# A change to a kernel

A Trainium2 kernel in Tile. Each change is traced through the code before it is run; then its result is given, and at the end why.

## The inputs

From the reference program:

~~~python
D_MODEL = 1024
BATCH = 1
SEQ = 512
DEPTH = 2
MLA_HEADS = 8
MLA_Q_LORA = 256
MLA_KV_LORA = 128
MLA_NOPE = 64
MLA_ROPE = 32
MLA_V = 64
MLA_WIDTH = MLA_HEADS * MLA_V
DIFF_HEADS = 4
DIFF_HEAD_DIM = 64
DIFF_WIDTH = DIFF_HEADS * 2 * DIFF_HEAD_DIM
DIFF_ROT = DIFF_HEAD_DIM // 4
ROPE_THETA = 500000.0
Q_BLOCK = 128
DEEPNORM_ALPHA = (2 * DEPTH) ** 0.25
DEEPNORM_BETA = (8 * DEPTH) ** -0.25
LN_EPS = 1e-5
RMS_EPS = 1e-6
IN_SPLITS = (MLA_Q_LORA, MLA_KV_LORA, MLA_ROPE, MLA_WIDTH,
             DIFF_WIDTH, DIFF_WIDTH, DIFF_WIDTH, DIFF_WIDTH, 2 * D_MODEL)
IN_COLS = sum(IN_SPLITS)
kernel_name = "hybrid_mla_diffattn_gated_deepnorm"
_drawn_inputs = setup_inputs
def setup_inputs(seed: int = 0) -> dict:
    key = jax.random.key(seed)
    ks = jax.random.split(key, 16)
    f32 = jnp.float32
    def nrm(k, shape, scale):
        return jax.random.normal(k, shape, f32) * scale
    return {
        "x": jax.random.normal(ks[0], (BATCH, SEQ, D_MODEL), f32),
        "w_in": nrm(ks[1], (DEPTH, D_MODEL, IN_COLS), D_MODEL ** -0.5),
        "g_q": 1.0 + nrm(ks[2], (DEPTH, MLA_Q_LORA), 0.02),
        "w_q_up": nrm(ks[3], (DEPTH, MLA_Q_LORA, MLA_HEADS * (MLA_NOPE + MLA_ROPE)), MLA_Q_LORA ** -0.5),
        "g_kv": 1.0 + nrm(ks[4], (DEPTH, MLA_KV_LORA), 0.02),
        "w_kv_up": nrm(ks[5], (DEPTH, MLA_KV_LORA, MLA_HEADS * (MLA_NOPE + MLA_V)), MLA_KV_LORA ** -0.5),
        "diff_lambda": nrm(ks[6], (DEPTH, 4, DIFF_HEAD_DIM), 0.1),
        "g_diff": 1.0 + nrm(ks[7], (DEPTH, 2 * DIFF_HEAD_DIM), 0.02),
        "w_branch_a": nrm(ks[8], (DEPTH, MLA_WIDTH, D_MODEL), MLA_WIDTH ** -0.5),
        "w_branch_b": nrm(ks[9], (DEPTH, DIFF_WIDTH, D_MODEL), DIFF_WIDTH ** -0.5),
        "b_merge": nrm(ks[10], (DEPTH, 2 * D_MODEL), 0.02),
        "w_out": nrm(ks[11], (DEPTH, D_MODEL, D_MODEL), D_MODEL ** -0.5 * DEEPNORM_BETA),
        "ln_gamma": 1.0 + nrm(ks[12], (DEPTH, D_MODEL), 0.02),
        "ln_beta": nrm(ks[13], (DEPTH, D_MODEL), 0.02),
    }
def setup_inputs(seed=0):
    import zlib
    import numpy as np
    out = dict(_drawn_inputs(seed))
    spreads = {}
    factors = {'g_q': 8.0,
     'w_q_up': 3.677,
     'g_kv': 8.0,
     'w_kv_up': 3.32,
     'diff_lambda': 3.052,
     'g_diff': 8.0,
     'w_branch_a': 3.306,
     'b_merge': 8.0}
    for name, (base, spread) in spreads.items():
        noise = np.random.default_rng([zlib.crc32(name.encode()), seed]).standard_normal(out[name].shape)
        drawn = base * np.exp(spread * noise) if base else spread * noise
        out[name] = __import__('jax').numpy.asarray(drawn.astype(out[name].dtype))
    for name, factor in factors.items():
        out[name] = (out[name] * factor).astype(out[name].dtype)
    return out
~~~

## The kernel

This version passes the check below.

~~~python
import math
from contextlib import ExitStack
import numpy as np
import concourse.bass as bass
import concourse.tile as tile
from concourse import mybir
from concourse.masks import make_identity
from concourse._compat import with_exitstack
F32 = mybir.dt.float32
F32R = mybir.dt.float32r
AF = mybir.ActivationFunctionType
ALU = mybir.AluOpType
AX = mybir.AxisListType
DEPTH = 2
DM = 1024
SEQ = 512
P = 128
NT = SEQ // P
KC = DM // P
EPS_RMS = 1e-6
EPS_DIFF = 1e-5
EPS_LN = 1e-5
ALPHA = (2 * DEPTH) ** 0.25
LAM_INIT = [0.8 - 0.6 * math.exp(-0.3 * l) for l in range(DEPTH)]
O_CQ, O_CKV, O_KR, O_GA, O_QD, O_KD, O_VD, O_GB, O_GT = (
    0, 256, 384, 416, 928, 1440, 1952, 2464, 2976)
SLOTS = (
    ["cq0", "cq1", "ckv", "kr", "ga0", "kvup", "qup0", "qup1"]
    + ["qd0", "kd0", "ga1", "qd1", "kd1", "ga2", "ga3"]
    + ["vd0", "gb0", "gtA0", "brA0", "gtA1", "vd1", "gb1", "qd2", "kd2", "gtA2", "brA1", "gtA3"]
    + ["vd2", "gb2", "qd3", "kd3", "gtA4", "brA2", "gtA5", "vd3", "gb3", "gtA6", "brA3", "gtA7"]
    + ["gtB0", "gtB1", "brB0", "gtB2", "gtB3", "brB1", "gtB4", "gtB5", "brB2", "gtB6", "gtB7", "brB3"]
    + [f"o{n}{k}" for n in range(4) for k in range(2)]
)
NS = len(SLOTS)
C_BM, C_GQ, C_GKV, C_GD, C_DL, NPRM = 0, 16, 18, 19, 20, 276
@with_exitstack
def hybrid_trunk(ctx: ExitStack, tc: tile.TileContext, x, xT, wts, prm, gb, tab, out):
    nc = tc.nc
    PSUM = bass.MemoryType.PSUM
    cst = ctx.enter_context(tc.tile_pool(name="cst", bufs=1))
    sb = ctx.enter_context(tc.tile_pool(name="sb", bufs=1))
    ps = ctx.enter_context(tc.tile_pool(name="ps", bufs=1, space=PSUM))
    dram = ctx.enter_context(tc.tile_pool(name="dram", bufs=1, space=bass.MemoryType.DRAM))
    uid = [0]
    def nm(s):
        uid[0] += 1
        return f"{s}_{uid[0]}"
    BUFS = dict(wr=2, wl=3, wh=4, qm=16, vs=8, lat=8, kv=4, y=8, tmp=4, p=8, pt=4, g=2)
    def t2(tag, dt=F32, w=512):
        return sb.tile([P, w], dt, tag=tag, name=nm(tag), bufs=BUFS[tag])
    def small(w, tag="sm", bufs=10):
        return sb.tile([P, w], F32, tag=f"{tag}{w}", name=nm(tag), bufs=bufs)
    PB = dict(acc=3, sc=2, tr=2, pv=1)
    def pt_(tag):
        return ps.tile([P, 512], F32, tag=tag, name=nm("ps" + tag), bufs=PB[tag])
    def fr(ap):
        return ap.bitcast(F32)
    ident = cst.tile([P, P], F32, name="ident")
    make_identity(nc, ident)
    ones = cst.tile([P, 1], F32, name="ones")
    nc.vector.memset(ones, 1.0)
    mhalf = cst.tile([P, 8], F32, name="mhalf")
    nc.vector.memset(mhalf, -0.5)
    xH = cst.tile([P, KC, SEQ], F32R, name="xH")
    xL = cst.tile([P, KC, SEQ], F32R, name="xL")
    tabs = cst.tile([P, 5, SEQ], F32, name="tabs")
    M_E, M_O, T_KR, T_COS, T_SIN = (tabs[:, i, :] for i in range(5))
    prms = cst.tile([P, DEPTH, NPRM], F32, name="prms")
    def load(src):
        raw = t2("wr", F32, 1024)
        nc.sync.dma_start(raw, src)
        return raw
    def slot(l, name):
        raw = load(wts[l, SLOTS.index(name)])
        hi, lo = t2("wh", F32R, 1024), t2("wl", F32R, 1024)
        nc.scalar.copy(hi, raw)
        nc.gpsimd.tensor_tensor(lo, raw, fr(hi), ALU.subtract)
        return hi, lo
    for i in range(KC // 2):
        raw = load(xT[:, i * 1024:(i + 1) * 1024])
        h = xH[:, 2 * i:2 * i + 2, :].rearrange("p a b -> p (a b)")
        nc.scalar.copy(h, raw)
        nc.vector.tensor_tensor(xL[:, 2 * i:2 * i + 2, :].rearrange("p a b -> p (a b)"),
                                raw, fr(h), ALU.subtract)
    nc.sync.dma_start(prms, prm)
    nc.sync.dma_start(tabs, tab)
    def mm3(o, lh, ll, rh, rl, start, stop):
        nc.tensor.matmul(o, lhsT=lh, rhs=rh, start=start, stop=False)
        nc.tensor.matmul(o, lhsT=lh, rhs=rl, start=False, stop=False)
        nc.tensor.matmul(o, lhsT=ll, rhs=rh, start=False, stop=stop)
    def proj(l, name, tag="acc"):
        hi, lo = slot(l, name)
        acc = pt_(tag)
        for k in range(KC):
            mm3(acc, hi[:, k * P:(k + 1) * P], lo[:, k * P:(k + 1) * P],
                xH[:, k, :], xL[:, k, :], k == 0, k == KC - 1)
        return acc
    def bcast(col):
        b = pt_("tr")
        for t in range(NT):
            nc.tensor.transpose(b[:, t * P:(t + 1) * P], col[:, t:t + 1].broadcast_to([P, P]), ident)
        return b
    def silu2(acc):
        th = t2("tmp")
        nc.scalar.activation(th, acc, AF.Tanh, scale=0.5)
        g = t2("g")
        nc.vector.scalar_tensor_tensor(g, th, 1.0, acc, ALU.add, ALU.mult)
        return g
    def split(full, tag, scale=None):
        h, lo = t2(tag, F32R), t2(tag, F32R)
        if scale is None:
            nc.scalar.copy(h, full)
            nc.vector.tensor_tensor(lo, full, fr(h), ALU.subtract)
        else:
            nc.scalar.mul(h, full, scale)
            nc.vector.scalar_tensor_tensor(lo, full, scale, fr(h), ALU.mult, ALU.subtract)
        return h, lo
    def soft(S, sums):
        m = small(1)
        nc.vector.tensor_reduce(m, S, axis=AX.X, op=ALU.max, negate=True)
        p = t2("p")
        nc.scalar.activation(p, S, AF.Exp, bias=m, scale=1.0, accum_out=sums)
        return p
    def keyT(pts, c):
        b = pt_("tr")
        for t in range(NT):
            nc.tensor.transpose(b[:, t * P:(t + 1) * P], pts[t][:, c * P:(c + 1) * P], ident)
        h, lo = t2("pt", F32R), t2("pt", F32R)
        nc.scalar.copy(h, b)
        nc.vector.tensor_tensor(lo, b, fr(h), ALU.subtract)
        return h, lo
    def layer(l):
        pr = prms[:, l, :]
        x1 = None
        prod = small(128, "dl", 1)
        dl = pr[:, C_DL:C_DL + 256].rearrange("p (a b c) -> p a b c", a=2, b=2)
        nc.vector.tensor_tensor(prod.rearrange("p (a c) -> p a c", a=2), dl[:, :, 0, :], dl[:, :, 1, :], ALU.mult)
        ex = small(2)
        nc.vector.tensor_reduce(ex, prod.rearrange("p (a c) -> p a c", a=2), axis=AX.X, op=ALU.add)
        nc.scalar.activation(ex, ex, AF.Exp)
        nlam = small(1, "nl", 2)
        nc.vector.scalar_tensor_tensor(nlam, ex[:, 1:2], -LAM_INIT[l], ex[:, 0:1], ALU.add, ALU.subtract)
        gsc = small(1, "gs", 2)
        nc.vector.tensor_scalar(gsc, pr[:, C_GD:C_GD + 1], 0.5 * (1.0 - LAM_INIT[l]), None, ALU.mult)
        bh = small(16, "bh", 2)
        nc.vector.tensor_scalar(bh, pr[:, C_BM:C_BM + 16], 0.5, None, ALU.mult)
        cg, sq = [], []
        for j, name in enumerate(("cq0", "cq1", "ckv")):
            acc = proj(l, name)
            c = t2("qm")
            col = C_GQ + j
            nc.scalar.activation(c, acc, AF.Copy, scale=pr[:, col:col + 1])
            s = t2("tmp")
            nc.scalar.activation(s, acc, AF.Square)
            cg.append(c)
            sq.append(s)
        acc = proj(l, "kr")
        krt = t2("tmp")
        nc.vector.tensor_tensor(krt, acc, T_KR, ALU.mult)
        ss = pt_("tr")
        for t in range(NT):
            tk = slice(t * P, (t + 1) * P)
            nc.tensor.matmul(ss[:, t:t + 1], lhsT=sq[0][:, tk], rhs=ones, start=True, stop=False)
            nc.tensor.matmul(ss[:, t:t + 1], lhsT=sq[1][:, tk], rhs=ones, start=False, stop=True)
            nc.tensor.matmul(ss[:, 4 + t:5 + t], lhsT=sq[2][:, tk], rhs=ones, start=True, stop=True)
        ms = small(8)
        nc.vector.tensor_scalar(ms[:, 0:4], ss[:, 0:4], 1.0 / 256, EPS_RMS, ALU.mult, ALU.add)
        nc.vector.tensor_scalar(ms[:, 4:8], ss[:, 4:8], 1.0 / 128, EPS_RMS, ALU.mult, ALU.add)
        rs = small(8)
        nc.gpsimd.tensor_tensor(rs, ms, mhalf, ALU.pow)
        bq = bcast(rs[:, 0:4])
        lat = []
        for j in range(2):
            nc.vector.tensor_tensor(cg[j], cg[j], bq, ALU.mult)
        bk = bcast(rs[:, 4:8])
        nc.vector.tensor_tensor(cg[2], cg[2], bk, ALU.mult)
        for j in (2, 0, 1):
            lat.append(split(cg[j], "lat"))
        ckv, cq = lat[0], lat[1:]
        KE = t2("kv", F32R), t2("kv", F32R)
        KO = t2("kv", F32R), t2("kv", F32R)
        krs = t2("tmp")
        nc.scalar.copy(krs[0:64], krt[64:128])
        nc.vector.tensor_tensor(krt[0:64], krt[0:64], krs[0:64], ALU.add)
        nc.scalar.copy(KO[0][0:64], krt[0:64])
        nc.vector.tensor_tensor(KO[1][0:64], krt[0:64], fr(KO[0][0:64]), ALU.subtract)
        for i in range(2):
            nc.scalar.copy(KE[i][64:128], fr(KO[i][0:64]))
        gate_acc = {}
        def gateA(c):
            gate_acc[c] = silu2(proj(l, f"ga{c}"))
        gateA(0)
        kvh, kvl = slot(l, "kvup")
        VS = []
        for t in range(NT):
            acc = pt_("acc")
            tk = slice(t * P, (t + 1) * P)
            mm3(acc, ckv[0][:, tk], ckv[1][:, tk], kvh[:, 512:1024], kvl[:, 512:1024], True, True)
            av = acc.rearrange("p (c e d) -> p c e d", e=2, d=64)
            for half in range(2):
                v = t2("vs", F32R)
                vv = v.rearrange("p (c e s d) -> p c e s d", e=2, s=2, d=64)
                a = av[:, 2 * half:2 * half + 2]
                for e in range(2):
                    nc.scalar.copy(vv[:, :, e, e, :], a[:, :, e, :])
                    nc.vector.tensor_tensor(vv[:, :, e, 1 - e, :], a[:, :, e, :], fr(vv[:, :, e, e, :]), ALU.subtract)
                VS.append(v)
        def keys(c):
            acc = pt_("acc")
            ck = slice(c * P, (c + 1) * P)
            mm3(acc, kvh[:, ck], kvl[:, ck], ckv[0], ckv[1], True, True)
            for e, K in enumerate((KE, KO)):
                r = slice(64 * e, 64 * e + 64)
                nc.scalar.copy(K[0][r], acc[r])
                nc.vector.tensor_tensor(K[1][r], acc[r], fr(K[0][r]), ALU.subtract)
        qup = [None, None]
        def query(h):
            if h % 4 == 0:
                qup[h // 4] = slot(l, f"qup{h // 4}")
            qh, ql = qup[h // 4]
            acc = pt_("acc")
            for k in range(2):
                o = ((h % 4) * 2 + k) * P
                mm3(acc, qh[:, o:o + P], ql[:, o:o + P], cq[k][0], cq[k][1], k == 0, k == 1)
            f = t2("tmp")
            nc.vector.tensor_tensor(f, acc, M_O if h % 2 else M_E, ALU.mult)
            return split(f, "qm")
        yA, yB, opair = [], [], [None, None]
        def mla_head(h, q):
            c, e = h // 2, h % 2
            KH, KL = KO if e else KE
            if e == 0:
                opair[0] = t2("tmp")
                opair[1] = small(8)
            sums = opair[1].rearrange("p (t e) -> p t e", e=2)
            pts = []
            for t in range(NT):
                S = pt_("sc")
                tk = slice(t * P, (t + 1) * P)
                mm3(S, q[0][:, tk], q[1][:, tk], KH, KL, True, True)
                pts.append(soft(S, sums[:, t, e:e + 1]))
            pv = pt_("pv")
            for kc in range(NT):
                ph, pl = keyT(pts, kc)
                v = VS[2 * kc + h // 4][:, (h % 4) * P:(h % 4 + 1) * P]
                nc.tensor.matmul(pv, lhsT=v, rhs=ph, start=kc == 0, stop=False)
                nc.tensor.matmul(pv, lhsT=v, rhs=pl, start=False, stop=kc == NT - 1)
            o = opair[0]
            a, b = slice(64 * e, 64 * e + 64), slice(64 - 64 * e, 128 - 64 * e)
            lo = t2("tmp")
            nc.scalar.copy(lo[a], pv[b])
            nc.vector.tensor_tensor(o[a], pv[a], lo[a], ALU.add)
            if e == 1:
                r = small(8)
                nc.vector.reciprocal(r, opair[1])
                rx = t2("tmp")
                nc.vector.tensor_scalar(rx.rearrange("p (a b) -> p a b", a=8),
                                        r.unsqueeze(2).broadcast_to([P, 8, 64]), 0.5, None, ALU.mult)
                b = pt_("tr")
                for t in range(NT):
                    nc.tensor.transpose(b[:, t * P:(t + 1) * P], rx[:, t * P:(t + 1) * P], ident)
                g = gate_acc.pop(c)
                nc.vector.tensor_tensor(g, g, b, ALU.mult)
                nc.gpsimd.tensor_tensor(o, o, g, ALU.mult)
                yA.append(split(o, "y"))
        mask = list(range(8, 16)) + list(range(8)) + list(range(16, 32))
        def rotary(acc):
            s = t2("tmp")
            nc.vector.stream_shuffle(s, acc, mask)
            nc.gpsimd.tensor_tensor(s, s, T_SIN, ALU.mult)
            f = t2("tmp")
            nc.vector.tensor_tensor(f, acc, T_COS, ALU.mult)
            nc.vector.tensor_tensor(f, f, s, ALU.add)
            return f
        A, B = slice(0, 64), slice(64, 128)
        def diff_q(h):
            f = rotary(proj(l, f"qd{h}"))
            TA, TB = t2("qm", F32R), t2("qm", F32R)
            nc.scalar.mul(TA[A], f[A], 0.125)
            nc.scalar.mul(TB[B], f[B], 0.125)
            nc.vector.scalar_tensor_tensor(TA[B], f[A], 0.125, fr(TA[A]), ALU.mult, ALU.subtract)
            nc.vector.scalar_tensor_tensor(TB[A], f[B], 0.125, fr(TB[B]), ALU.mult, ALU.subtract)
            return TA, TB
        def diff_k(h):
            f = rotary(proj(l, f"kd{h}"))
            KA, KB, KL = (t2("qm", F32R) for _ in range(3))
            nc.scalar.copy(KA[A], f[A])
            nc.scalar.copy(KB[B], f[B])
            nc.scalar.copy(KA[B], fr(KA[A]))
            nc.scalar.copy(KB[A], fr(KB[B]))
            nc.vector.tensor_tensor(KL[A], f[A], fr(KA[A]), ALU.subtract)
            nc.vector.tensor_tensor(KL[B], f[B], fr(KB[B]), ALU.subtract)
            return KA, KB, KL
        def diff_v(h):
            acc = proj(l, f"vd{h}")
            f = t2("tmp")
            nc.scalar.copy(f, acc)
            b = pt_("tr")
            for t in range(NT):
                nc.tensor.transpose(b[:, t * P:(t + 1) * P], f[:, t * P:(t + 1) * P], ident)
            h_, l_ = t2("kv", F32R), t2("kv", F32R)
            nc.scalar.copy(h_, b)
            nc.vector.tensor_tensor(l_, b, fr(h_), ALU.subtract)
            return h_, l_
        def diff_head(h, q, k, v, g):
            TA, TB = q
            KA, KB, KL = k
            s1, s2 = small(4), small(4)
            pts = []
            for t in range(NT):
                tk = slice(t * P, (t + 1) * P)
                S = pt_("sc")
                nc.tensor.matmul(S, lhsT=TA[:, tk], rhs=KA, start=True, stop=False)
                nc.tensor.matmul(S, lhsT=TA[A, tk], rhs=KL[A], start=False, stop=True)
                p1 = soft(S, s1[:, t:t + 1])
                S = pt_("sc")
                nc.tensor.matmul(S, lhsT=TB[:, tk], rhs=KB, start=True, stop=False)
                nc.tensor.matmul(S, lhsT=TB[B, tk], rhs=KL[B], start=False, stop=True)
                p2 = soft(S, s2[:, t:t + 1])
                cf = small(1)
                nc.vector.reciprocal(cf, s2[:, t:t + 1])
                nc.vector.scalar_tensor_tensor(cf, cf, nlam, s1[:, t:t + 1], ALU.mult, ALU.mult)
                nc.vector.scalar_tensor_tensor(p1, p2, cf, p1, ALU.mult, ALU.add)
                pts.append(p1)
            pv = pt_("pv")
            for kc in range(NT):
                ph, pl = keyT(pts, kc)
                kk = slice(kc * P, (kc + 1) * P)
                mm3(pv, v[0][:, kk], v[1][:, kk], ph, pl, kc == 0, kc == NT - 1)
            sq = t2("tmp")
            nc.scalar.activation(sq, pv, AF.Square)
            ss = pt_("tr")
            for t in range(NT):
                nc.tensor.matmul(ss[:, t:t + 1], lhsT=sq[:, t * P:(t + 1) * P], rhs=ones, start=True, stop=True)
            e = small(4)
            nc.vector.scalar_tensor_tensor(e, s1, EPS_DIFF, s1, ALU.mult, ALU.mult)
            nc.vector.scalar_tensor_tensor(e, ss[:, 0:4], 1.0 / 128, e, ALU.mult, ALU.add)
            r = small(4)
            nc.gpsimd.tensor_tensor(r, e, mhalf[:, 0:4], ALU.pow)
            b = bcast(r)
            nc.vector.scalar_tensor_tensor(g, b, gsc, g, ALU.mult, ALU.mult)
            y = t2("tmp")
            nc.vector.tensor_tensor(y, pv, g, ALU.mult)
            yB.append(split(y, "lat"))
        br = [None, None]
        def branch(which, c, ys):
            if c % 2 == 0:
                br[which] = slot(l, f"br{'AB'[which]}{c // 2}")
            bhh, bll = br[which]
            acc = pt_("acc")
            for k in range(4):
                o = ((c % 2) * 4 + k) * P
                mm3(acc, bhh[:, o:o + P], bll[:, o:o + P], ys[k][0], ys[k][1], k == 0, k == 3)
            return acc
        def gate(which, c):
            acc = proj(l, f"gt{'AB'[which]}{c}")
            th = t2("tmp")
            col = which * 8 + c
            nc.scalar.activation(th, acc, AF.Tanh, bias=bh[:, col:col + 1], scale=0.5)
            return th
        mA = []
        def mergeA(c, th):
            acc = branch(0, c, yA)
            m = t2("vs")
            nc.vector.scalar_tensor_tensor(m, th, 1.0, acc, ALU.add, ALU.mult)
            mA.append(m)
        keys(0)
        q = query(0)
        qd, kd, vd, gB = {}, {}, {}, {}
        fill = {
            0: [lambda: qd.setdefault(0, diff_q(0))],
            1: [lambda: kd.setdefault(0, diff_k(0)), lambda: gateA(1)],
            2: [],
            3: [lambda: qd.setdefault(1, diff_q(1))],
            4: [lambda: kd.setdefault(1, diff_k(1)), lambda: gateA(2)],
            5: [],
            6: [lambda: gateA(3)],
            7: [],
        }
        for h in range(8):
            nq = None
            mla_head(h, q)
            if h < 7:
                if h % 2 == 1:
                    keys((h + 1) // 2)
                nq = query(h + 1)
            for f in fill[h]:
                f()
            q = nq
        vd[0] = diff_v(0)
        gB[0] = silu2(proj(l, "gb0"))
        hold = {}
        dfill = {
            0: ["gA0", "mA0", "gA1", "mA1", "v1", "b1", "q2", "k2", "gA2", "mA2", "gA3", "mA3"],
            1: ["v2", "b2", "q3", "k3", "gA4", "mA4", "gA5", "mA5"],
            2: ["v3", "b3", "gA6", "mA6", "gA7", "mA7"],
            3: [],
        }
        for h in range(4):
            diff_head(h, qd[h], kd[h], vd[h], gB[h])
            for f in dfill[h]:
                i = int(f[-1])
                if f[0] == "g":
                    hold[i] = gate(0, i)
                elif f[0] == "m":
                    mergeA(i, hold.pop(i))
                elif f[0] == "v":
                    vd[i] = diff_v(i)
                elif f[0] == "b":
                    gB[i] = silu2(proj(l, f"gb{i}"))
                elif f[0] == "q":
                    qd[i] = diff_q(i)
                elif f[0] == "k":
                    kd[i] = diff_k(i)
        merged = []
        for c2 in range(4):
            ths = [gate(1, 2 * c2), gate(1, 2 * c2 + 1)]
            for i in range(2):
                c = 2 * c2 + i
                acc = branch(1, c, yB)
                th = ths[i]
                nc.vector.scalar_tensor_tensor(th, th, 1.0, acc, ALU.add, ALU.mult)
                nc.vector.tensor_tensor(th, th, mA[c], ALU.add)
                merged.append(split(th, "qm", 0.5))
        src = x if l == 0 else xs
        R = {}
        for n in range(2):
            for t in range(NT):
                R[t, n] = t2("y")
                nc.sync.dma_start(R[t, n], src[t * P:(t + 1) * P, n * 512:(n + 1) * 512])
        gbt = []
        for i in range(4):
            v = t2("p")
            nc.sync.dma_start(v, gb[l, :, i * 512:(i + 1) * 512])
            gbt.append(v)
        st = [small(12, "bn", 4) for _ in range(NT)]
        for n in range(4):
            ws = [slot(l, f"o{n}{k}") for k in range(2)]
            for t in range(NT):
                tk = slice(t * P, (t + 1) * P)
                acc = pt_("acc")[:, 0:256]
                for k in range(KC):
                    wh, wl = ws[k // 4]
                    o = (k % 4) * 256
                    mm3(acc, merged[k][0][:, tk], merged[k][1][:, tk],
                        wh[:, o:o + 256], wl[:, o:o + 256], k == 0, k == KC - 1)
                r = R[t, n // 2][:, (n % 2) * 256:(n % 2) * 256 + 256]
                nc.vector.scalar_tensor_tensor(r, r, ALPHA, acc, ALU.mult, ALU.add)
                if n % 2 == 1:
                    nc.vector.bn_stats(st[t][:, 3 * n - 3:3 * n + 3], R[t, n // 2])
                if n < 3:
                    continue
                mv = small(2)
                nc.vector.bn_aggr(mv, st[t])
                ve = small(1)
                nc.vector.tensor_scalar(ve, mv[:, 1:2], EPS_LN, None, ALU.add)
                rstd = small(1)
                nc.gpsimd.tensor_tensor(rstd, ve, mhalf[:, 0:1], ALU.pow)
                nmr = small(1)
                nc.vector.scalar_tensor_tensor(nmr, mv[:, 0:1], -1.0, rstd, ALU.mult, ALU.mult)
                for i in range(2):
                    r = R[t, i]
                    nc.scalar.activation(r, r, AF.Identity, bias=nmr, scale=rstd)
                    nc.vector.tensor_tensor(r, r, gbt[i], ALU.mult)
                    nc.gpsimd.tensor_tensor(r, r, gbt[2 + i], ALU.add)
                    dst = out if l == DEPTH - 1 else xs
                    nc.sync.dma_start(dst[tk, i * 512:(i + 1) * 512], r)
                    if l < DEPTH - 1:
                        b = pt_("tr")
                        for j in range(4):
                            nc.tensor.transpose(b[:, j * P:(j + 1) * P], r[:, j * P:(j + 1) * P], ident)
                        bv = b.rearrange("p (a b) -> p a b", a=4)
                        nc.scalar.copy(xH[:, 4 * i:4 * i + 4, tk], bv)
                        nc.vector.tensor_tensor(xL[:, 4 * i:4 * i + 4, tk], bv, fr(xH[:, 4 * i:4 * i + 4, tk]), ALU.subtract)
    xs = dram.tile([SEQ, DM], F32, name="x_scratch")
    for l in range(DEPTH):
        layer(l)
def _fm(w, cols):
    a = w[:, cols]
    k = w.shape[0] // P
    return a.reshape(k, P, -1).transpose(1, 0, 2)
def _pack(i, l):
    w_in, qu, kvu = i["w_in"][l], i["w_q_up"][l], i["w_kv_up"][l]
    r = np.arange
    kr = O_KR + r(32)
    krs = O_KR + np.concatenate([r(16, 32), r(16)])
    outs = []
    for s in SLOTS:
        c = int(s[-1]) if s[-1].isdigit() else 0
        if s.startswith("cq"):
            a = _fm(w_in, O_CQ + c * P + r(P))
        elif s == "ckv":
            a = _fm(w_in, O_CKV + r(P))
        elif s == "kr":
            a = _fm(w_in, np.concatenate([kr, kr, krs, krs]))
        elif s[:2] in ("ga", "qd", "kd", "vd", "gb"):
            o = dict(ga=O_GA, qd=O_QD, kd=O_KD, vd=O_VD, gb=O_GB)[s[:2]]
            a = _fm(w_in, o + c * P + r(P))
        elif s.startswith("gt"):
            a = _fm(w_in, O_GT + (DM if s[2] == "B" else 0) + c * P + r(P))
        elif s.startswith("qup"):
            hs = []
            for h in range(4 * c, 4 * c + 4):
                no, ro = h * 96 + r(64), h * 96 + 64 + r(32)
                sw = h * 96 + 64 + np.concatenate([r(16, 32), r(16)])
                hs.append(_fm(qu, np.concatenate([no, ro, sw] if h % 2 == 0 else [ro, sw, no])))
            a = np.stack(hs, 1)
        elif s == "kvup":
            no = np.concatenate([h * P + r(64) for h in range(8)])
            v = np.concatenate([h * P + 64 + r(64) for h in range(8)])
            a = kvu[:, np.concatenate([no, v])]
        elif s.startswith("br"):
            w = i["w_branch_a" if s[2] == "A" else "w_branch_b"][l]
            a = np.stack([_fm(w, (2 * c + cc) * P + r(P)) for cc in range(2)], 1)
        else:
            n = int(s[1])
            w = i["w_out"][l][4 * c * P:(4 * c + 4) * P]
            a = _fm(w, n * 256 + r(256))
        outs.append(a.reshape(P, 1024))
    return np.stack(outs)
def _tables():
    def cs(half):
        e = -np.arange(half, dtype=np.float32) / np.float32(half)
        inv = np.power(500000.0, e.astype(np.float64)).astype(np.float32)
        a = (np.arange(SEQ, dtype=np.float32)[:, None] * inv[None]).astype(np.float64)
        c, s = np.cos(a).T, np.sin(a).T
        return np.concatenate([c, c]), np.concatenate([-s, s])
    c32, s32 = cs(16)
    c16, s16 = cs(8)
    sc = 1.0 / math.sqrt(96)
    no = np.full((64, SEQ), sc)
    rp = np.concatenate([c32 * sc, s32 * sc])
    one, zero = np.ones((48, SEQ)), np.zeros((48, SEQ))
    t = [np.concatenate([no, rp]), np.concatenate([rp, no]),
         np.concatenate([c32, c32, s32, s32]),
         np.concatenate([c16, one, c16, one]), np.concatenate([s16, zero, s16, zero])]
    return np.stack(t, 1).astype(np.float32)
def _layout(i):
    i = {k: np.asarray(v) for k, v in i.items()}
    x = np.ascontiguousarray(i["x"][0])
    xT = x.T.reshape(KC, P, SEQ).transpose(1, 0, 2).reshape(P, KC * SEQ)
    prm = []
    for l in range(DEPTH):
        prm.append(np.concatenate([
            i["b_merge"][l].reshape(16, P).T, i["g_q"][l].reshape(2, P).T, i["g_kv"][l].reshape(1, P).T,
            i["g_diff"][l].reshape(1, P).T, np.broadcast_to(i["diff_lambda"][l].reshape(1, 256), (P, 256))], 1))
    gb = np.stack([np.broadcast_to(np.concatenate([i["ln_gamma"][l], i["ln_beta"][l]])[None], (P, 2 * DM))
                   for l in range(DEPTH)])
    a = dict(x=x, xT=xT, wts=np.stack([_pack(i, l) for l in range(DEPTH)]), prm=np.stack(prm, 1), gb=gb, tab=_tables())
    return {k: np.ascontiguousarray(v) for k, v in a.items()}
_INS = ["x", "xT", "wts", "prm", "gb", "tab"]
def _build(arrays):
    import concourse.bacc as _bacc
    nc = _bacc.Bacc("TRN2", target_bir_lowering=False, num_devices=1)
    args = [nc.dram_tensor(f"in_{n}_dram", arrays[n].shape, F32, kind="ExternalInput").ap() for n in _INS]
    args.append(nc.dram_tensor("out_0_dram", (SEQ, DM), F32, kind="ExternalOutput").ap())
    with tile.TileContext(nc) as tc:
        hybrid_trunk(tc, *args)
    return nc
def kernel(**inputs):
    from concourse.bass_utils import run_bass_kernel_spmd as _run
    arrays = _layout(inputs)
    nc = _build(arrays)
    r = _run(nc, [{f"in_{n}_dram": arrays[n] for n in _INS}], core_ids=[0])
    return r.results[0]["out_0_dram"].reshape(1, SEQ, DM)
~~~

## The check

Each version is built for the chip and then run in the instruction-level simulator with its race detector on. The run must end, and the outputs must be finite and agree with the reference within bounds. A version can fail by a data race, a semaphore race, a deadlock, NaN or inf, wrong values, a read of memory that it has not written, or a refusal by the build. The simulator fills memory that was never written with NaN and refuses most reads of bytes that still belong to an earlier tile. Tile gives a tile its slot at its first write; tiles of one tag take their slots in the order in which the code first writes them, while other ready work may be reordered; a deadlock over slots is found when the kernel is built. The race detector takes semaphore waits and drains, with what follows from them, as order. Queue order serves between TensorE's matmuls and transposes, except in the row-tile case below; on another engine it does not order a compute instruction's write after an earlier compute instruction's read, whatever the distance. It also counts as data races, when nothing orders them, two engines on one PSUM bank and 32-partition quadrant, reads included; two matmuls from different row tiles of one tiling mode into one bank and quadrant; and two Pool instructions in which different Q7 cores both read or both write the same 16 partitions, the cores being counted from each operand's start partition. A wait on an engine's compute instruction covers its earlier compute instructions. Most reads of SBUF or PSUM bytes last written under another tensor's name are refused, padding included.

## Change 1, to the kernel above

~~~diff
--- before.py
+++ after.py
@@ -20,6 +20,7 @@
 EPS_RMS = 1e-6
 EPS_DIFF = 1e-5
 EPS_LN = 1e-5
+MLA_SCALE = 1.0 / math.sqrt(96)
 ALPHA = (2 * DEPTH) ** 0.25
 LAM_INIT = [0.8 - 0.6 * math.exp(-0.3 * l) for l in range(DEPTH)]
 O_CQ, O_CKV, O_KR, O_GA, O_QD, O_KD, O_VD, O_GB, O_GT = (
@@ -27,8 +28,8 @@
 SLOTS = (
     ["cq0", "cq1", "ckv", "kr", "ga0", "kvup", "qup0", "qup1"]
     + ["qd0", "kd0", "ga1", "qd1", "kd1", "ga2", "ga3"]
-    + ["vd0", "gb0", "gtA0", "brA0", "gtA1", "vd1", "gb1", "qd2", "kd2", "gtA2", "brA1", "gtA3"]
-    + ["vd2", "gb2", "qd3", "kd3", "gtA4", "brA2", "gtA5", "vd3", "gb3", "gtA6", "brA3", "gtA7"]
+    + ["vd00", "vd01", "gb0", "gtA0", "brA0", "gtA1", "gb1", "qd2", "kd2", "gtA2", "brA1", "gtA3"]
+    + ["vd10", "vd11", "gb2", "qd3", "kd3", "gtA4", "brA2", "gtA5", "gb3", "gtA6", "brA3", "gtA7"]
     + ["gtB0", "gtB1", "brB0", "gtB2", "gtB3", "brB1", "gtB4", "gtB5", "brB2", "gtB6", "gtB7", "brB3"]
     + [f"o{n}{k}" for n in range(4) for k in range(2)]
 )
@@ -46,7 +47,7 @@
     def nm(s):
         uid[0] += 1
         return f"{s}_{uid[0]}"
-    BUFS = dict(wr=2, wl=3, wh=4, qm=16, vs=8, lat=8, kv=4, y=8, tmp=4, p=8, pt=4, g=2)
+    BUFS = dict(wr=2, wl=3, wh=3, qm=16, vs=8, lat=8, kv=8, y=8, tmp=4, p=8, pt=4, g=2)
     def t2(tag, dt=F32, w=512):
         return sb.tile([P, w], dt, tag=tag, name=nm(tag), bufs=BUFS[tag])
     def small(w, tag="sm", bufs=10):
@@ -64,8 +65,8 @@
     nc.vector.memset(mhalf, -0.5)
     xH = cst.tile([P, KC, SEQ], F32R, name="xH")
     xL = cst.tile([P, KC, SEQ], F32R, name="xL")
-    tabs = cst.tile([P, 5, SEQ], F32, name="tabs")
-    M_E, M_O, T_KR, T_COS, T_SIN = (tabs[:, i, :] for i in range(5))
+    tabs = cst.tile([P, 3, SEQ], F32, name="tabs")
+    T_MLA, T_COS, T_SIN = (tabs[:, i, :] for i in range(3))
     prms = cst.tile([P, DEPTH, NPRM], F32, name="prms")
     def load(src):
         raw = t2("wr", F32, 1024)
@@ -77,14 +78,11 @@
         nc.scalar.copy(hi, raw)
         nc.gpsimd.tensor_tensor(lo, raw, fr(hi), ALU.subtract)
         return hi, lo
-    for i in range(KC // 2):
-        raw = load(xT[:, i * 1024:(i + 1) * 1024])
-        h = xH[:, 2 * i:2 * i + 2, :].rearrange("p a b -> p (a b)")
-        nc.scalar.copy(h, raw)
-        nc.vector.tensor_tensor(xL[:, 2 * i:2 * i + 2, :].rearrange("p a b -> p (a b)"),
-                                raw, fr(h), ALU.subtract)
-    nc.sync.dma_start(prms, prm)
-    nc.sync.dma_start(tabs, tab)
+    def load_x(k):
+        raw = t2("p")
+        nc.sync.dma_start(raw, xT[:, k * SEQ:(k + 1) * SEQ])
+        nc.scalar.copy(xH[:, k, :], raw)
+        nc.vector.tensor_tensor(xL[:, k, :], raw, fr(xH[:, k, :]), ALU.subtract)
     def mm3(o, lh, ll, rh, rl, start, stop):
         nc.tensor.matmul(o, lhsT=lh, rhs=rh, start=start, stop=False)
         nc.tensor.matmul(o, lhsT=lh, rhs=rl, start=False, stop=False)
@@ -96,6 +94,25 @@
             mm3(acc, hi[:, k * P:(k + 1) * P], lo[:, k * P:(k + 1) * P],
                 xH[:, k, :], xL[:, k, :], k == 0, k == KC - 1)
         return acc
+    def first(l, names):
+        if l == 0:
+            nc.sync.dma_start(prms, prm)
+            ws = []
+            for i, n in enumerate(names):
+                ws.append(slot(l, n))
+                for k in range(3 * i, min(3 * i + 3, KC)):
+                    load_x(k)
+            nc.sync.dma_start(tabs, tab)
+        else:
+            ws = [slot(l, n) for n in names]
+        accs = [pt_("acc") for _ in names]
+        for hf in ((0, 512),) if l == 0 else ((0, 256), (256, 512)):
+            tk = slice(*hf)
+            for acc, (hi, lo) in zip(accs, ws):
+                for k in range(KC):
+                    mm3(acc[:, tk], hi[:, k * P:(k + 1) * P], lo[:, k * P:(k + 1) * P],
+                        xH[:, k, tk], xL[:, k, tk], k == 0, k == KC - 1)
+        return accs
     def bcast(col):
         b = pt_("tr")
         for t in range(NT):
@@ -132,7 +149,18 @@
         return h, lo
     def layer(l):
         pr = prms[:, l, :]
+        A, B = slice(0, 64), slice(64, 128)
         x1 = None
+        cg, sq = [], []
+        accs = first(l, ("cq0", "cq1", "ckv"))
+        for j, acc in enumerate(accs):
+            c = t2("qm")
+            col = C_GQ + j
+            nc.scalar.activation(c, acc, AF.Copy, scale=pr[:, col:col + 1])
+            s = t2("tmp")
+            nc.scalar.activation(s, acc, AF.Square)
+            cg.append(c)
+            sq.append(s)
         prod = small(128, "dl", 1)
         dl = pr[:, C_DL:C_DL + 256].rearrange("p (a b c) -> p a b c", a=2, b=2)
         nc.vector.tensor_tensor(prod.rearrange("p (a c) -> p a c", a=2), dl[:, :, 0, :], dl[:, :, 1, :], ALU.mult)
@@ -145,19 +173,9 @@
         nc.vector.tensor_scalar(gsc, pr[:, C_GD:C_GD + 1], 0.5 * (1.0 - LAM_INIT[l]), None, ALU.mult)
         bh = small(16, "bh", 2)
         nc.vector.tensor_scalar(bh, pr[:, C_BM:C_BM + 16], 0.5, None, ALU.mult)
-        cg, sq = [], []
-        for j, name in enumerate(("cq0", "cq1", "ckv")):
-            acc = proj(l, name)
-            c = t2("qm")
-            col = C_GQ + j
-            nc.scalar.activation(c, acc, AF.Copy, scale=pr[:, col:col + 1])
-            s = t2("tmp")
-            nc.scalar.activation(s, acc, AF.Square)
-            cg.append(c)
-            sq.append(s)
         acc = proj(l, "kr")
         krt = t2("tmp")
-        nc.vector.tensor_tensor(krt, acc, T_KR, ALU.mult)
+        nc.vector.tensor_tensor(krt[64:128], acc[64:128], T_MLA[64:128], ALU.mult)
         ss = pt_("tr")
         for t in range(NT):
             tk = slice(t * P, (t + 1) * P)
@@ -181,12 +199,14 @@
         KE = t2("kv", F32R), t2("kv", F32R)
         KO = t2("kv", F32R), t2("kv", F32R)
         krs = t2("tmp")
-        nc.scalar.copy(krs[0:64], krt[64:128])
-        nc.vector.tensor_tensor(krt[0:64], krt[0:64], krs[0:64], ALU.add)
-        nc.scalar.copy(KO[0][0:64], krt[0:64])
-        nc.vector.tensor_tensor(KO[1][0:64], krt[0:64], fr(KO[0][0:64]), ALU.subtract)
+        r1, r2, r12 = slice(64, 96), slice(96, 128), slice(64, 128)
+        nc.scalar.copy(krs[r1], krt[r2])
+        nc.vector.tensor_tensor(krt[r1], krt[r1], krs[r1], ALU.add)
+        nc.scalar.mul(KE[0][r1], krt[r1], MLA_SCALE)
+        nc.vector.scalar_tensor_tensor(KE[1][r1], krt[r1], MLA_SCALE, fr(KE[0][r1]), ALU.mult, ALU.subtract)
         for i in range(2):
-            nc.scalar.copy(KE[i][64:128], fr(KO[i][0:64]))
+            nc.scalar.copy(KE[i][r2], fr(KE[i][r1]))
+            nc.scalar.copy(KO[i][r12], fr(KE[i][r12]))
         gate_acc = {}
         def gateA(c):
             gate_acc[c] = silu2(proj(l, f"ga{c}"))
@@ -212,8 +232,8 @@
             mm3(acc, kvh[:, ck], kvl[:, ck], ckv[0], ckv[1], True, True)
             for e, K in enumerate((KE, KO)):
                 r = slice(64 * e, 64 * e + 64)
-                nc.scalar.copy(K[0][r], acc[r])
-                nc.vector.tensor_tensor(K[1][r], acc[r], fr(K[0][r]), ALU.subtract)
+                nc.scalar.mul(K[0][A], acc[r], MLA_SCALE)
+                nc.vector.scalar_tensor_tensor(K[1][A], acc[r], MLA_SCALE, fr(K[0][A]), ALU.mult, ALU.subtract)
         qup = [None, None]
         def query(h):
             if h % 4 == 0:
@@ -224,7 +244,7 @@
                 o = ((h % 4) * 2 + k) * P
                 mm3(acc, qh[:, o:o + P], ql[:, o:o + P], cq[k][0], cq[k][1], k == 0, k == 1)
             f = t2("tmp")
-            nc.vector.tensor_tensor(f, acc, M_O if h % 2 else M_E, ALU.mult)
+            nc.vector.tensor_tensor(f, acc, T_MLA, ALU.mult)
             return split(f, "qm")
         yA, yB, opair = [], [], [None, None]
         def mla_head(h, q):
@@ -273,7 +293,6 @@
             nc.vector.tensor_tensor(f, acc, T_COS, ALU.mult)
             nc.vector.tensor_tensor(f, f, s, ALU.add)
             return f
-        A, B = slice(0, 64), slice(64, 128)
         def diff_q(h):
             f = rotary(proj(l, f"qd{h}"))
             TA, TB = t2("qm", F32R), t2("qm", F32R)
@@ -284,39 +303,42 @@
             return TA, TB
         def diff_k(h):
             f = rotary(proj(l, f"kd{h}"))
-            KA, KB, KL = (t2("qm", F32R) for _ in range(3))
+            KA, KB, KLA, KLB = (t2("qm", F32R) for _ in range(4))
             nc.scalar.copy(KA[A], f[A])
             nc.scalar.copy(KB[B], f[B])
-            nc.scalar.copy(KA[B], fr(KA[A]))
-            nc.scalar.copy(KB[A], fr(KB[B]))
-            nc.vector.tensor_tensor(KL[A], f[A], fr(KA[A]), ALU.subtract)
-            nc.vector.tensor_tensor(KL[B], f[B], fr(KB[B]), ALU.subtract)
-            return KA, KB, KL
-        def diff_v(h):
-            acc = proj(l, f"vd{h}")
-            f = t2("tmp")
-            nc.scalar.copy(f, acc)
-            b = pt_("tr")
-            for t in range(NT):
-                nc.tensor.transpose(b[:, t * P:(t + 1) * P], f[:, t * P:(t + 1) * P], ident)
-            h_, l_ = t2("kv", F32R), t2("kv", F32R)
-            nc.scalar.copy(h_, b)
-            nc.vector.tensor_tensor(l_, b, fr(h_), ALU.subtract)
-            return h_, l_
+            nc.vector.tensor_tensor(KLA[A], f[A], fr(KA[A]), ALU.subtract)
+            nc.vector.tensor_tensor(KLB[B], f[B], fr(KB[B]), ALU.subtract)
+            for x in (KA, KLA):
+                nc.scalar.copy(x[B], fr(x[A]))
+            for x in (KB, KLB):
+                nc.scalar.copy(x[A], fr(x[B]))
+            return KA, KLA, KB, KLB
+        def diff_v(c):
+            ws = [slot(l, f"vd{c}{i}") for i in range(2)]
+            out = []
+            for hf in range(2):
+                acc = pt_("acc")
+                for i in range(2):
+                    tk = slice((2 * hf + i) * P, (2 * hf + i + 1) * P)
+                    for k in range(KC):
+                        o = (k % 4) * 256
+                        mm3(acc[:, i * 256:(i + 1) * 256], xH[:, k, tk], xL[:, k, tk],
+                            ws[k // 4][0][:, o:o + 256], ws[k // 4][1][:, o:o + 256], k == 0, k == KC - 1)
+                out.append(split(acc, "kv"))
+            return out
         def diff_head(h, q, k, v, g):
             TA, TB = q
-            KA, KB, KL = k
             s1, s2 = small(4), small(4)
             pts = []
             for t in range(NT):
                 tk = slice(t * P, (t + 1) * P)
                 S = pt_("sc")
-                nc.tensor.matmul(S, lhsT=TA[:, tk], rhs=KA, start=True, stop=False)
-                nc.tensor.matmul(S, lhsT=TA[A, tk], rhs=KL[A], start=False, stop=True)
+                nc.tensor.matmul(S, lhsT=TA[:, tk], rhs=k[0], start=True, stop=False)
+                nc.tensor.matmul(S, lhsT=TA[:, tk], rhs=k[1], start=False, stop=True)
                 p1 = soft(S, s1[:, t:t + 1])
                 S = pt_("sc")
-                nc.tensor.matmul(S, lhsT=TB[:, tk], rhs=KB, start=True, stop=False)
-                nc.tensor.matmul(S, lhsT=TB[B, tk], rhs=KL[B], start=False, stop=True)
+                nc.tensor.matmul(S, lhsT=TB[:, tk], rhs=k[2], start=True, stop=False)
+                nc.tensor.matmul(S, lhsT=TB[:, tk], rhs=k[3], start=False, stop=True)
                 p2 = soft(S, s2[:, t:t + 1])
                 cf = small(1)
                 nc.vector.reciprocal(cf, s2[:, t:t + 1])
@@ -326,8 +348,9 @@
             pv = pt_("pv")
             for kc in range(NT):
                 ph, pl = keyT(pts, kc)
-                kk = slice(kc * P, (kc + 1) * P)
-                mm3(pv, v[0][:, kk], v[1][:, kk], ph, pl, kc == 0, kc == NT - 1)
+                o = (kc % 2) * 256 + (h % 2) * P
+                vh, vl = v[kc // 2]
+                mm3(pv, vh[:, o:o + P], vl[:, o:o + P], ph, pl, kc == 0, kc == NT - 1)
             sq = t2("tmp")
             nc.scalar.activation(sq, pv, AF.Square)
             ss = pt_("tr")
@@ -392,13 +415,13 @@
         gB[0] = silu2(proj(l, "gb0"))
         hold = {}
         dfill = {
-            0: ["gA0", "mA0", "gA1", "mA1", "v1", "b1", "q2", "k2", "gA2", "mA2", "gA3", "mA3"],
-            1: ["v2", "b2", "q3", "k3", "gA4", "mA4", "gA5", "mA5"],
-            2: ["v3", "b3", "gA6", "mA6", "gA7", "mA7"],
+            0: ["gA0", "mA0", "gA1", "mA1", "b1", "q2", "k2", "gA2", "mA2", "gA3", "mA3"],
+            1: ["v1", "b2", "q3", "k3", "gA4", "mA4", "gA5", "mA5"],
+            2: ["b3", "gA6", "mA6", "gA7", "mA7"],
             3: [],
         }
         for h in range(4):
-            diff_head(h, qd[h], kd[h], vd[h], gB[h])
+            diff_head(h, qd[h], kd[h], vd[h // 2], gB[h])
             for f in dfill[h]:
                 i = int(f[-1])
                 if f[0] == "g":
@@ -493,9 +516,11 @@
         elif s == "ckv":
             a = _fm(w_in, O_CKV + r(P))
         elif s == "kr":
-            a = _fm(w_in, np.concatenate([kr, kr, krs, krs]))
-        elif s[:2] in ("ga", "qd", "kd", "vd", "gb"):
-            o = dict(ga=O_GA, qd=O_QD, kd=O_KD, vd=O_VD, gb=O_GB)[s[:2]]
+            a = _fm(w_in, np.concatenate([kr, krs, kr, krs]))
+        elif s.startswith("vd"):
+            a = _fm(w_in, O_VD + int(s[2]) * 256 + r(256))[:, 4 * c:4 * c + 4]
+        elif s[:2] in ("ga", "qd", "kd", "gb"):
+            o = dict(ga=O_GA, qd=O_QD, kd=O_KD, gb=O_GB)[s[:2]]
             a = _fm(w_in, o + c * P + r(P))
         elif s.startswith("gt"):
             a = _fm(w_in, O_GT + (DM if s[2] == "B" else 0) + c * P + r(P))
@@ -504,7 +529,7 @@
             for h in range(4 * c, 4 * c + 4):
                 no, ro = h * 96 + r(64), h * 96 + 64 + r(32)
                 sw = h * 96 + 64 + np.concatenate([r(16, 32), r(16)])
-                hs.append(_fm(qu, np.concatenate([no, ro, sw] if h % 2 == 0 else [ro, sw, no])))
+                hs.append(_fm(qu, np.concatenate([no, ro, sw])))
             a = np.stack(hs, 1)
         elif s == "kvup":
             no = np.concatenate([h * P + r(64) for h in range(8)])
@@ -528,12 +553,8 @@
         return np.concatenate([c, c]), np.concatenate([-s, s])
     c32, s32 = cs(16)
     c16, s16 = cs(8)
-    sc = 1.0 / math.sqrt(96)
-    no = np.full((64, SEQ), sc)
-    rp = np.concatenate([c32 * sc, s32 * sc])
     one, zero = np.ones((48, SEQ)), np.zeros((48, SEQ))
-    t = [np.concatenate([no, rp]), np.concatenate([rp, no]),
-         np.concatenate([c32, c32, s32, s32]),
+    t = [np.concatenate([np.ones((64, SEQ)), c32, s32]),
          np.concatenate([c16, one, c16, one]), np.concatenate([s16, zero, s16, zero])]
     return np.stack(t, 1).astype(np.float32)
 def _layout(i):
~~~

### Trace

1. Hunks in order.
- `MLA_SCALE` is added. In `SLOTS`, the `vd` slots become `vd00, vd01, vd10, vd11`.
- `BUFS`: `wh` 4→3, `kv` 4→8. `tabs` 5→3 planes.
- The x load becomes `load_x` (tag `p`). `first` runs cq0, cq1 and ckv together on three `acc` banks.
- In `layer`, the cg/sq block moves up and `A, B` are defined earlier.
- `kr` uses rows 64:128 only. KE/KO get one common row layout, and `keys` writes rows 0:64 with a scale.
- `query` multiplies by `T_MLA`. `diff_k` returns four `qm` tiles. `diff_v` makes token-major values for two heads (`kv`, `acc`). `diff_head` indexes them.
- `dfill`, `_pack` and `_tables` follow.

2. Space. `wh` loses 4096 B per partition, `tabs` loses 2 × 2048 B, and `kv` gains 4 × 2048 B. The net is 4096 + 4096 − 8192 = 0.

3. Do three `wh` slots suffice? Each `hi` is read by the same `mm3` groups as its `lo`, and `wl` already had 3.
- `first` holds three; `kr` takes cq0's slot once cq0's matmuls are done, and these wait on nothing from `kr`.
- In the MLA heads, kvup plus one qup plus one projection make 3.
- New: `diff_v` holds two. `diff_v(0)` runs after head 7, when kvup (last read by `keys(3)`) and qup1 (`query(7)`) are dead. `"v1"` opens `dfill[1]`, after `mA3` finished brA1. At most two slots are needed there.
- The o loop holds two. In layer 1, cq0 takes the third slot and cq1 waits only for the n=3 matmuls of layer 0. No cycle.

4. `load_x` trips: i=0 gives k=0..2, i=1 gives 3..5, i=2 gives range(6, 8). All eight planes of xH/xL are written before the first matmul in the code. Eight `p` tiles fit 8 slots and are released by their two readers. `prms` is loaded before the scales read it; `tabs` is loaded before the first `T_MLA` read, in `krt`.

5. `first`, layer 1: halves (0,256) and (256,512) share a bank. Does `start=True` of the second half damage the first? The Trainium skill's PSUM page says the flag clears written-bits over the bank but not data; the first half's group has ended at k=7, so its sums stay. The `acc` tiles are first written in order 0, 1, 2, and their slots come from layer 0's last accs, which the vector engine drains. The second half waits for the xH columns 256:512 that Tile tracks. Closed.

6. `kr`. Packed columns are [kr, krs, kr, krs]; rows 64:96 are kr and 96:128 are krs. `T_MLA` rows 64:96 hold c32, 96:128 hold s32. The product gives kr·c and krs·s; `krs[r1]` copies rows 96:128 to 64:96 and the add completes the rotation. Rows 0:64 of `krt` stay unwritten: are they read? Every later read is `krt[r1]` or `krt[r2]`, so no. Both add inputs start at partition 64.

7. KE/KO coverage. `KE[0][r1]`, `KE[1][r1]` are written, then `KE[i][r2]` from r1, then `KO[i][r12]` from KE. Rows 0:64 come from `keys(0)`, before `mla_head(0)`: e=0 takes acc[0:64] into KE, e=1 takes acc[64:128] into KO. All 128 rows are written before `mm3(S, ..., KH, KL)`. Later `keys` calls, after odd heads, overwrite rows already used; Tile orders that against the earlier matmul reads.

8. Legality in `keys`, e=1: `scalar_tensor_tensor(K[1][A], acc[r], ..., fr(K[0][A]))` has PSUM input at partition 64 and SBUF input at 0. Is that refused? The VectorE page's compiler check compares start partitions of SBUF inputs, and only one is in SBUF here. The hang clause also needs two SBUF tensor inputs. One PSUM input is within the limit. It stays the least familiar operand pair.

9. MLA values. q rows are [no, ro, sw] for every head, times [1, c, s]. Key rows are [nope, k, k], each scaled by 1/√96. The score is (no·nope + (ro·c + sw·s)·k)/√96, scaled once: previously the query tables carried that factor, and now only the keys do. The low part subtracts the rounded scaled value from the scaled full value. Equal.

10. `qm` count: persistent through the MLA heads are qd0 2, kd0 4, qd1 2, kd1 4 = 12. `query(h+1)` is built after `mla_head(h)`, so in code order at most two more are needed, and even with both q pairs it is 16 of 16. In the diff heads two (q,k) sets give 12. `merged` needs 16, after `diff_head(3)` frees all. Fits.

11. `diff_k`/`diff_head`. KA and KLA hold high and low of rows A in both halves; TA holds q high in A and low in B. The two matmuls give all four products. The B side mirrors this: KB[A] and KLB[A] are copied from B after B is written. The `x` there is local to `diff_k`, so `src = x` is untouched; likewise `out` in `diff_v`.

12. `diff_v`. Packing gives [P, 8, 256] cut to [:, 4c:4c+4], so slot k//4 at (k%4)·256 is contraction chunk k. Output rows are 128 tokens, 256 columns for two heads. Bank halves: i=0 ends before i=1 starts, so data stays, as in step 5. For kc=3, h=3: v[1], o = 256 + 128 = 384, which is token block 3, head 3 of pair 1. Orientation matches the earlier transposed tile. `vd[h // 2]` for h=2 is vd[1], made in `dfill[1]`.

13. `kv` slots: KE/KO 4 plus vd[0] 4 = 8. vd[1] reuses KE/KO, whose last reader was head 7. Layer 1 takes vd[0]'s slots, free after head 1. Closed.

14. `_tables`: 64+32+32 and 16+48+16+48 rows make 128, stacked to [128, 3, 512], which matches `tabs`.

15. Weighing: no fault was found. The riskiest new access is the mixed-partition read in `keys`, closed by `acc[r]` being in PSUM with a single SBUF input; next comes sharing a bank between halves, closed by each group ending before the next `start`. The forecast is a pass.

Verdict before the run: it passes the check (chance of passing: 85 in 100).

### Result

The version passed the check.

## Why change 1 passed

A near version read memory that it had not written, or went out of bounds:

~~~text
RuntimeError: Attempt to read data for sbuf tensor prms_78 (id: 12) accessed memory that's uninitialized
~~~

From that version to this one:

~~~diff
--- before.py
+++ after.py
@@ -152,4 +152,14 @@
         A, B = slice(0, 64), slice(64, 128)
         x1 = None
+        cg, sq = [], []
+        accs = first(l, ("cq0", "cq1", "ckv"))
+        for j, acc in enumerate(accs):
+            c = t2("qm")
+            col = C_GQ + j
+            nc.scalar.activation(c, acc, AF.Copy, scale=pr[:, col:col + 1])
+            s = t2("tmp")
+            nc.scalar.activation(s, acc, AF.Square)
+            cg.append(c)
+            sq.append(s)
         prod = small(128, "dl", 1)
         dl = pr[:, C_DL:C_DL + 256].rearrange("p (a b c) -> p a b c", a=2, b=2)
@@ -164,14 +174,4 @@
         bh = small(16, "bh", 2)
         nc.vector.tensor_scalar(bh, pr[:, C_BM:C_BM + 16], 0.5, None, ALU.mult)
-        cg, sq = [], []
-        accs = first(l, ("cq0", "cq1", "ckv"))
-        for j, acc in enumerate(accs):
-            c = t2("qm")
-            col = C_GQ + j
-            nc.scalar.activation(c, acc, AF.Copy, scale=pr[:, col:col + 1])
-            s = t2("tmp")
-            nc.scalar.activation(s, acc, AF.Square)
-            cg.append(c)
-            sq.append(s)
         acc = proj(l, "kr")
         krt = t2("tmp")
~~~

The easiest place to break is the load of `prms`. The change removes `nc.sync.dma_start(prms, prm)` from the code ahead of `layer` and puts it inside `first`, under `if l == 0`. From then on, every reader of `pr = prms[:, l, :]` in layer 0 must stand after the call to `first`.

The line that keeps this right is `accs = first(l, ("cq0", "cq1", "ckv"))`. It stands above the `scale=pr[:, col:col + 1]` loop, above `prod` with its view `dl = pr[:, C_DL:C_DL + 256]`, and above `gsc` and `bh`. Tile tracks dependencies on accesses already traced, so these reads wait for the DMA.

In the near version `first` stood after `bh`. The reads for `prod`, `gsc` and `bh` were therefore written before any write of `prms`, and no earlier write existed for them to wait on. The message names `prms_78` as uninitialized. It does not name the reader, which is likely the multiply into `prod`, the first one written. The deciding rule, that never-written memory may as a rule not be read, comes from the check and the message.

`load_x` and the `tabs` load are also ahead of their first readers.

The trace in hindsight. Step 4 decided it, in part: "`prms` is loaded before the scales read it" is true, but it leaves out `prod`, `gsc` and `bh`, the reads that the near version placed too early. Step 15 ranked the `keys` operands as the riskiest access instead. The pass settles, for this check, the doubts on `keys` with `acc[r]`, the half-bank groups of `first` and `diff_v`, and the slots of `wh`, `qm` and `kv`. It shows nothing about the chip.

To carry over. When a load moves out of common setup into a helper, list every reader of that tile, views such as `pr` and `dl` included, and check that each stands after the helper's first call.
